# A change to a kernel

A Trainium2 kernel in raw Bass. Each change is traced through the code before it is run; then its result is given, and at the end why.

## The inputs

From the reference program:

~~~python
D_MODEL = 1024
BATCH = 1
SEQ = 256
DEPTH = 2
DEC_BATCH = 8
DEC_SEQ = 1
PAST_LEN = 2048
PAGE_SIZE = 128
MIX_WIDTH = D_MODEL
MLSTM_WIDTH = MIX_WIDTH // 2
POOL_WIDTH = MIX_WIDTH - MLSTM_WIDTH
MLSTM_HEADS = 4
HEAD_DIM = MLSTM_WIDTH // MLSTM_HEADS
MLSTM_CHUNK = 64
POOL_WINDOWS = (2, 4, 8, 16)
POOL_GROUPS = len(POOL_WINDOWS)
POOL_GROUP = POOL_WIDTH // POOL_GROUPS
POOL_BUF = max(POOL_WINDOWS) - 1
PROJ_WIDTH = 4 * MLSTM_WIDTH + POOL_WIDTH + 2 * MLSTM_HEADS
PEER_HEADS = 8
PEER_NKEYS = 128
PEER_EXPERTS = PEER_NKEYS * PEER_NKEYS
PEER_QDIM = 256
PEER_HALF = PEER_QDIM // 2
PEER_TOPK = 16
PEER_BLOCK = 128
PLE_DIM = 256
EPS = 1e-6
kernel_name = "hymba_mlstm_pool_peer_step"
_drawn_inputs = setup_inputs
def setup_inputs(seed: int = 0) -> dict:
    key = jax.random.key(seed)
    ks = jax.random.split(key, 24)
    f32 = jnp.float32
    nrm = lambda k, s, sc: jax.random.normal(k, s, f32) * sc
    b_gate = jnp.concatenate([nrm(ks[10], (DEPTH, MLSTM_HEADS), 0.1),
                              3.0 + nrm(ks[11], (DEPTH, MLSTM_HEADS), 0.1)], axis=-1)
    return {
        "x_prompt": nrm(ks[0], (BATCH, SEQ, D_MODEL), 1.0),
        "x_sample": nrm(ks[1], (DEC_BATCH, DEC_SEQ, D_MODEL), 1.0),
        "p_prompt": nrm(ks[2], (DEPTH, BATCH, SEQ, PLE_DIM), 1.0),
        "p_sample": nrm(ks[3], (DEPTH, DEC_BATCH, DEC_SEQ, PLE_DIM), 1.0),
        "state_C": nrm(ks[4], (DEPTH, DEC_BATCH, MLSTM_HEADS, HEAD_DIM, HEAD_DIM), 1.0),
        "state_n": nrm(ks[5], (DEPTH, DEC_BATCH, MLSTM_HEADS, HEAD_DIM), 1.0),
        "state_m": nrm(ks[6], (DEPTH, DEC_BATCH, MLSTM_HEADS), 0.5),
        "state_pool": nrm(ks[7], (DEPTH, DEC_BATCH, POOL_BUF, POOL_WIDTH), 1.0),
        "w_in": nrm(ks[8], (DEPTH, D_MODEL, PROJ_WIDTH), D_MODEL ** -0.5),
        "b_gate": b_gate,
        "mlstm_norm": 1.0 + nrm(ks[9], (DEPTH, MLSTM_WIDTH), 0.05),
        "w_pool": nrm(ks[12], (DEPTH, POOL_GROUPS, POOL_GROUP, POOL_GROUP), POOL_GROUP ** -0.5),
        "pool_scale": 1.0 + nrm(ks[13], (DEPTH, POOL_WIDTH), 0.05),
        "w_out": nrm(ks[14], (DEPTH, MIX_WIDTH, D_MODEL), MIX_WIDTH ** -0.5),
        "norm1": 1.0 + nrm(ks[15], (DEPTH, D_MODEL), 0.05),
        "norm2": 1.0 + nrm(ks[16], (DEPTH, D_MODEL), 0.05),
        "peer_wq": nrm(ks[17], (DEPTH, D_MODEL, PEER_HEADS * PEER_QDIM), D_MODEL ** -0.5),
        "peer_keys": nrm(ks[18], (DEPTH, 2, PEER_HEADS, PEER_NKEYS, PEER_HALF), PEER_HALF ** -0.5),
        "peer_u": nrm(ks[19], (DEPTH, PEER_EXPERTS, D_MODEL), D_MODEL ** -0.5),
        "peer_v": nrm(ks[20], (DEPTH, PEER_EXPERTS, D_MODEL), 0.1),
        "w_ple": nrm(ks[21], (DEPTH, PLE_DIM, D_MODEL), PLE_DIM ** -0.5),
        "w_gate": nrm(ks[22], (DEPTH, D_MODEL, D_MODEL), D_MODEL ** -0.5),
        "norm_f": 1.0 + nrm(ks[23], (D_MODEL,), 0.05),
    }
def setup_inputs(seed=0):
    import zlib
    import numpy as np
    out = dict(_drawn_inputs(seed))
    spreads = {}
    factors = {'mlstm_norm': 2.727, 'norm2': 4.615}
    for name, (base, spread) in spreads.items():
        noise = np.random.default_rng([zlib.crc32(name.encode()), seed]).standard_normal(out[name].shape)
        drawn = base * np.exp(spread * noise) if base else spread * noise
        out[name] = __import__('jax').numpy.asarray(drawn.astype(out[name].dtype))
    for name, factor in factors.items():
        out[name] = (out[name] * factor).astype(out[name].dtype)
    return out
~~~

## The kernel

This version passes the check below. Parts that the changes do not touch are left out, as marked.

~~~python
from contextlib import ExitStack
import concourse.bass as bass
import numpy as np
from concourse import mybir
F32 = mybir.dt.float32
U32 = mybir.dt.uint32
ALU = mybir.AluOpType
ACT = mybir.ActivationFunctionType
AX = mybir.AxisListType.X
DEPTH, SEQ, DEC, D = 2, 256, 8, 1024
HEADS, HD, POOLW = 4, 128, 512
WINDOWS = (2, 4, 8, 16)
TAIL = max(WINDOWS) - 1
PH, NKEYS, EXPERTS, TOPK = 8, 128, 16384, 16
# ... lines 15 to 23 left out
EARLY = sum(TOPK // 2 // (a + 1) for a in range(TOPK // 2))
# ... lines 25 to 30 left out
HALF = 2 * P
WRING = 3
BANKS = 5
# ... lines 34 to 42 left out
KIND = ["A", "B", "S", "A", "B", "S"]
PASS_TILES = [[0], [1, 2], [3], [4, 5]]
# ... lines 45 to 47 left out
PARTS = {"A": 2, "B": 2, "S": 1}
EACH = {kind: PAIRS // (P // n) for kind, n in TOKENS.items()}
# ... lines 50 to 53 left out
    for early in (True, False):
# ... lines 55 to 61 left out
FIRST = 4
# ... lines 63 to 74 left out
def stage_front(p):
    tiles = PASS_TILES[p]
    big, small = tiles[0], tiles[1:]
# ... lines 78 to 138 left out
    for j in (0, FIRST, 1, 2, 3) if p == 0 else range(4):
# ... lines 140 to 146 left out
        if (p, j) == (0, 1):
            add("weigh_keys", big)
        for t in tiles:
            add("match", t, j)
        if (p, j) == (0, 1):
            add("state", big)
        for h0, h1 in (((0, 1),) if j == 0 else ((1, 2),)) if p == 0 and j in (0, FIRST) else ((2 * j, 2 * j + 2),):
            add("rank", big, 2 * h0, 2 * h1)
            if p == 0:
                if h0:
                    add("lists", big, h0, h1)
                add("pairs", big, h0, h1)
                add("best", big, h0, h1)
                add("turn_index", big, h0, h1)
                add("soften", big, h0, h1)
                add("choose", big, h0, h1)
                add("turn_prob", big, h0, h1)
        if p and j % 2:
            add("lists", big, 2 * j - 2, 2 * j + 2)
            add("pairs", big, 2 * j - 2, 2 * j + 2)
            add("best", big, 2 * j - 2, 2 * j)
            add("best", big, 2 * j, 2 * j + 2)
    if p:
        add("turn_index", big, 0, PH)
        add("soften", big, 0, PH)
        add("choose", big, 0, PH)
        add("turn_prob", big, 0, PH)
    for t in small:
        add("rank", t, 0, 1)
        add("sources", t)
        add("pairs", t, 0, 1)
        add("best", t, 0, 1)
        add("soften", t, 0, 1)
        add("choose", t, 0, 1)
# ... lines 181 to 190 stand in the diff
    tiles = PASS_TILES[p]
    out = []
    if p == LAST:
        big, small = tiles
        out += [("embed", p)]
        for t in tiles:
            out += [("turn3", t)] + [("gate", p, j, h, t) for j in range(2) for h in range(2)]
            out += [("apply", t, 0), ("apply", t, 1), ("final", t), ("norm", t, "final")]
        return out
    for t in tiles:
        out.append(("turn3", t))
    for h in range(4):
        for t in tiles:
            out.append(("gate", p, h // 2, h % 2, t))
    out.append(("embed", p))
    if layer_of(tiles[0]) == DEPTH - 1:
        for t in tiles:
            out.append(("final", t))
        for t in tiles:
            out.append(("norm", t, "final"))
    return out
def gathers():
    return [(t, part, i) for p in range(4) for t in PASS_TILES[p] for part in range(PARTS[KIND[t]]) for i in range(EACH[KIND[t]])]
GATHERS = gathers()
PLACE = {g: n for n, g in enumerate(GATHERS)}
PARTS_IN_ORDER = [g[:2] for g in GATHERS if g[2] == 0]
def last_of(t, part):
    return PLACE[t, part, EACH[KIND[t]] - 1]
# ... lines 219 to 225 stand in the diff
def vals_line():
    out = []
    for g in GATHERS:
        out.append(("vals", *g))
        if g[2] + 1 == EACH[KIND[g[0]]]:
            out.append(("place", *g[:2]))
    return out
def head_of_gather(t, i):
    return 0 if KIND[t] == "S" else i // PER_HEAD
# ... lines 235 to 278 stand in the diff
OPENS = {"turn": 2, "turn2": 2, "turn3": 2, "gates": 1, "cum": 1, "spread": 1, "turn_qk": 2, "scores": 1, "turn_prod": 1, "values": 2,
         "state_args": 1, "state": 2, "sample_args": 1, "sample_read": 2, "sample_write": 2, "heads": 1, "pool_r": 1, "pool": 1,
# ... lines 281 to 287 stand in the diff
        return e[4]
    return PASS_TILES[e[1]][-1] if e[0] == "embed" else e[1]
def steps_of(e):
    stage, kind = e[0], KIND[tile_of(e)]
    out = SMALL[stage] if kind == "S" and stage in SMALL else STEPS[stage]
    if stage in DENSE and e[3] == 0:
        return out[:1]
    if stage == "query" and e[1] == 0 and e[2] in (0, FIRST):
        return tuple((engine, us / 2) for engine, us in out)
    if stage == "norm" and e[2] == "turn2":
        return out[:-1] + (("DVE", 2.9 if kind == "S" else 1.7),)
    if stage == "match" and kind == "S" and e[2] < 3:
        return (("PE", 0.0),)
    if stage == "values" and kind == "B":
        return (("PE", 2.4), ("ACT", 1.6), ("DVE", 1.0))
    if stage == "weigh":
        return (("DVE", 0.3), ("ACT", 2.0))
    if stage == "rank":
        return (("DVE", 0.4 + 1.2 * (e[3] - e[2])),)
    if stage == "best":
        return (("DVE", 1.0 + 2.5 * (e[3] - e[2])),)
    if e == ("pairs", 0, 0, 1):
        return (("DVE", 4.0),)
    if e == ("embed", LAST):
        return (("PE", 4.5), ("ACT", 1.8))
    return out
def opens(e):
    kind = KIND[tile_of(e)]
    if e[0] in DENSE:
        return 1 - e[3]
    if e[0] == "embed":
        return 2 * len(PASS_TILES[e[1]])
    if e[0] == "norm":
        return int(kind == "S")
    if e[0] in ("turn", "turn2", "turn3"):
        return 1 if kind == "S" else 2
    if e[0] == "match" and kind == "S":
# ... lines 325 to 327 left out
    if e[0] == "pairs" and e[1:3] == (0, 0) or e[0] == "place" and kind == "S":
        return 0
    return OPENS.get(e[0], 0)
def table_of(e):
    if e[0] == "project":
        return "sigmoid" if e[2:4] == (3, 1) else None
    if e[0] == "norm":
        return "sqrt" if KIND[e[1]] == "S" else None
    if e[0] == "gate" and not e[3] or e[0] in ("turn", "turn2", "final") and KIND[e[1]] == "S":
        return None
# ... lines 338 to 348 stand in the diff
            found.append(("state", t - 1))
        if stage == "turn3":
            found = [("place", t, PARTS[KIND[t]] - 1)]
        if stage == "apply":
            found.append(("gate", e[1] if e[1] < 0 else LAST, e[2], 1, t))
        out[e], last[stage, t] = found, e
    return out
class Line:
    def __init__(self, entries, after=()):
        self.entries, self.after = entries, after
        self.left = {engine: [(e, i) for e in entries for i, step in enumerate(steps_of(e)) if step[0] == engine] for engine in ("PE", "ACT", "DVE")}
        for queue in self.left.values():
            queue.reverse()
    def head(self, engine):
        if any(line.left[engine] for line in self.after) or not self.left[engine]:
            return None
        return self.left[engine][-1]
class Planner:
    def __init__(self, stage_order, ranked, lines):
        self.needs, self.ranked, self.lines = needs_of(stage_order), ranked, lines
# ... lines 369 to 374 stand in the diff
        self.landed, self.pool, self.dma = [], 0.0, 0.0
    def finish_of(self, e):
        return self.ended.get((e, len(steps_of(e)) - 1))
    def known(self, n, stage):
        t, part, i = GATHERS[n]
        e = ("turn_s", t) if KIND[t] == "S" else BATCHES[stage, t, head_of_gather(t, i)]
        return self.finish_of(e)
    def issue(self):
        while len(self.landed) < len(GATHERS):
            n = len(self.landed)
            ready = self.known(n, "turn_index")
            slot = self.finish_of(("vals", *GATHERS[n - RING])) if n >= RING else 0.0
# ... lines 387 to 393 stand in the diff
        return any(self.known(k, "turn_prob") is None for k in range(n, min(len(GATHERS), n + AHEAD)))
# ... lines 395 to 400 stand in the diff
            if nth:
                waits.append(self.ended.get((("dots", *PARTS_IN_ORDER[nth - 1], EACH[KIND[PARTS_IN_ORDER[nth - 1][0]]] - 1), 0)))
        if stage == "dots":
            n = PLACE[e[1:]]
            waits += [self.landed[n] if n < len(self.landed) else None, self.finish_of(("show", *e[1:3])), self.known(n, "turn_prob")]
        if stage == "vals":
            waits.append(self.finish_of(("dots", *e[1:])))
            nth = PARTS_IN_ORDER.index(e[1:3])
            if e[3] == 0 and nth:
                waits.append(self.ended.get((("place", *PARTS_IN_ORDER[nth - 1]), 0)))
        if stage == "place":
            waits.append(self.finish_of(("vals", *e[1:], EACH[KIND[t]] - 1)))
        if stage in DENSE + ("embed",) and half_key(e) != APART:
            n = self.halves.index(half_key(e)) if half_key(e) in self.halves else len(self.halves)
            if n >= WRING:
                waits.append(self.half_free[n - WRING] if n - WRING < len(self.half_free) else None)
# ... lines 417 to 428 stand in the diff
                if use >= BANKS:
                    if self.freed_at[use - BANKS] is None:
                        return None
                    at = max(at, self.freed_at[use - BANKS])
        return at
    def rank_of(self, line, e, short, dry):
        if line is self.ranked:
            return 0 if short else 3
        if e[0] in ("dots", "vals", "show", "place"):
            return 1 if dry else 3 if e[0] in ("show", "place") else 4
        return 2
    def plan(self):
        while True:
            self.issue()
# ... lines 443 to 449 stand in the diff
                    at = head and self.ready(*head)
                    if at is not None:
                        found.append((max(at, self.at[engine]), self.rank_of(line, head[0], short, dry), line, head))
                if not found:
                    continue
                soonest = min(f[0] for f in found)
                first = min((f for f in found if f[0] <= soonest + 0.2), key=lambda f: f[1])
                if best is None or first[0] < best[0]:
                    best = (first[0], engine, first[2], first[3])
            if best is None:
                break
            self.commit(*best)
        if any(line.left[engine] for line in self.lines for engine in self.at):
            raise ValueError([(line.left[engine][-1], engine) for line in self.lines for engine in self.at if line.left[engine]])
    def commit(self, begin, engine, line, head):
        e, i = head
        line.left[engine].pop()
        us = steps_of(e)[i][1]
        if engine == "PE":
            if begin - self.at["PE"] > COLD_AFTER:
# ... lines 470 to 478 left out
        if engine == "ACT":
# ... lines 480 to 484 left out
        self.at[engine] = self.ended[e, i] = end
        self.order[engine].append(e)
        if engine == "PE" or e not in self.begun:
# ... lines 488 to 492 left out
        if engine == "PE" and e[0] in DENSE + ("embed",):
            if half_key(e) not in self.halves:
                self.halves.append(half_key(e))
            if e[:3] != ("query", 0, 0) and (e[0] == "embed" or tile_of(e) == PASS_TILES[e[1]][-1]):
                start = max(self.half_dma - 1.0, end + 1.0)
                self.half_dma = start + (SHARED if self.dma > start else ALONE)
                self.dma = max(self.dma, start) + ROW
                self.half_free.append(self.half_dma)
BATCHES = {}
def make_schedule():
    first, second = stage_front(0), stage_front(1)
    alone = [e for e in second if tile_of(e) == 1 or e[0] in ("turn", "norm", "gates", "forget", "project")]
    alone = alone[:next(i for i, e in enumerate(alone) if e[0] == "mix")]
    others = [e for e in second if e not in alone]
    ready = 1 + first.index(("turn_prob", 0, 0, 1))
    early, rest = first[:ready], first[ready:]
    third, fourth, closing = stage_back(0) + stage_front(2), stage_back(1) + stage_front(3), stage_back(2) + stage_back(3)
    stages = first + alone + others + third + fourth + closing
    for e in stages:
        if e[0] in ("turn_index", "turn_prob"):
            BATCHES.update({(e[0], e[1], h): e for h in range(e[2], e[3])})
    silent = [e for e in stages if e[0] == "layer"]
    lines = [Line([e for e in early if e not in silent])]
# ... lines 516 to 523 stand in the diff
    for e in silent:
        planner.begun[e] = planner.begun[stages[stages.index(e) + 1]]
    every = silent + stages + dots_line() + vals_line()
    seen, entries = set(), []
    for e in every:
        if e not in seen:
            seen.add(e)
            entries.append(e)
    return sorted(entries, key=lambda e: planner.begun[e]), planner.order, planner
# ... lines 533 to 540 left out
def chosen_by(tile, head):
    n = 0
    for e in SCHEDULE:
        n += e[0] == ("choose" if KIND[tile_of(e)] == "S" else "best") if e[0] in ("best", "choose") else 0
# ... lines 545 to 548 left out
    return chosen_by(tile, (1 if KIND[tile] == "S" else PH) - 1)
def roots(stage, tile, lanes=True):
    n = 0
    for e in SCHEDULE:
        n += (lanes or KIND[e[1]] != "S") if e[0] == "norm" else 0
        if e == ("norm", tile, stage):
# ... lines 555 to 559 left out
    return sum(KIND[t] != "S" for t in range(tile + 1))
# ... lines 561 to 571 left out
    return 1 + [e[1] for e in SCHEDULE if e[0] == "norm" and e[2] == "final"].index(tile)
# ... lines 573 to 576 left out
def build(nc, a):
    with ExitStack() as ctx:
# ... lines 579 to 585 left out
        keys = sb("keys", P, 2 * PH, NKEYS)
        gain2 = sb("gain2", P, D + HALF)
# ... lines 588 to 597 left out
        w_pool = sb("w_pool", P, 4, P)
# ... lines 599 to 613 left out
        state = sb("state", P, HEADS, HD + 1)
# ... lines 615 to 621 left out
        match = scratch[:, 0:2048]
# ... lines 623 to 634 left out
        last = sb("last_mb", P, 8)
# ... lines 636 to 660 left out
        index = {t: sb(f"index_{t}", P, PARTS[t], EACH[t], dt=U32) for t in "ABS"}
        share = {t: sb(f"share_{t}", P, PARTS[t], EACH[t]) for t in "ABS"}
        dots = {t: sb(f"dots_{t}", P, PARTS[t], EACH[t]) for t in "ABS"}
# ... lines 664 to 674 left out
        layer_in, emb_in, states_in = sem("layer_in"), sem("emb_in"), sem("states_in")
# ... lines 676 to 719 left out
        def _(pe):
# ... lines 721 to 774 left out
            def turn(t):
# ... lines 776 to 783 left out
            def norm(t, stage):
                if KIND[t] != "S":
                    return
                pe.wait_ge(squared, 2 * layer_of(t) + ("turn", "turn2", "final").index(stage) + 1)
                ps = opened("norm", t, stage)
                closed(pe.matmul(ps[:, 0:1], const("lane_sum"), squares[:, :], start=True, stop=True), "norm", t, stage)
            def gates(t):
# ... lines 791 to 805 left out
            def project(p, j, h, t):
# ... lines 807 to 813 left out
            def spread(t):
                pe.wait_ge(lead_diag, count(("cum",), ("cum", t)))
# ... lines 816 to 852 left out
            def state_args(t):
                pe.wait_ge(decay_args, count(("spread",), ("spread", t)))
                ps = opened("last", t)
                closed(pe.matmul(ps[:, 0:8], const("ident")[:, P - 1:P].to_broadcast([P, P]), mb[:, :], start=True, stop=True), "last", t)
            def state_update(t):
                pe.wait_ge(k_weighted, count(("state",), ("state", t)))
# ... lines 859 to 878 left out
            def sample_write(t, b):
# ... lines 880 to 885 left out
            def heads(t):
# ... lines 887 to 917 left out
            def pool(t):
                m = ROWS[KIND[t]]
                emptied(pe, "pool_r", t)
                pe.wait_ge(layer_in, 48 * (layer_of(t) + 1))
# ... lines 922 to 926 left out
            def mix(p, j, h, t):
                dense("mix", p, j, h, t, ("heads", t), ("pool_z", t))
            def turn2(t):
                turn_rows("turn2", t, [("mix", t, 0), ("mix", t, 1)])
            def query(p, j, h, t):
                dense("query", p, j, h, t, *turned_parts("turn2", t))
            def turn_pq(t, j):
# ... lines 934 to 941 left out
            def match_keys(t, j):
                kind = KIND[t]
                emptied(pe, "turn_pq", t, j)
                if j == 0:
                    pe.wait_ge(layer_in, 48 * (layer_of(t) + 1))
# ... lines 947 to 957 left out
            def lists(t, h0, h1):
                m = 2 * TOPK * (h1 - h0)
                pe.wait_ge(lists_ready, count(("lists",), ("lists", t, h0, h1)))
# ... lines 961 to 964 left out
            def pairs(t, h0, h1):
# ... lines 966 to 992 left out
            def turn_index(t, h0, h1):
                pe.wait_ge(index_ready, chosen_by(t, h1 - 1))
                by_token("turn_index", chosen, t, h0, h1)
            def turn_prob(t, h0, h1):
# ... lines 997 to 1005 left out
            def show(t, part):
# ... lines 1007 to 1042 left out
            def place(t, part):
                if KIND[t] == "S":
                    return
                pe.wait_ge(acc_read, PARTS_IN_ORDER.index((t, part)) + 1)
# ... lines 1047 to 1050 left out
            def turn3(t):
                if KIND[t] == "S":
                    pe.wait_ge(acc_read, PARTS_IN_ORDER.index((t, 0)) + 1)
# ... lines 1054 to 1057 left out
            def gate(p, j, h, t):
                dense("gate", p, j, h, t, *turned_parts("turn3", t))
            def embed(p):
# ... lines 1061 to 1074 left out
            do = {"turn": turn, "norm": norm, "gates": gates, "project": project, "cum": cumulate, "spread": spread,
# ... lines 1076 to 1079 left out
                  "embed": embed, "turn_index": turn_index, "turn_prob": turn_prob, "turn_s": turn_s, "show": show,
                  "vals": vals, "place": place}
            for e in ORDER["PE"]:
# ... lines 1083 to 1102 left out
        def _(sp):
            ahead = AT["eps"][0] + 1
            sp.dma_start(consts[:, 0:ahead], a["consts"][:, 0:ahead]).then_inc(ident_in, 16)
            sp.dma_start(x["A"][:, :], a["x"][0:P, :]).then_inc(x_in, 16)
            sp.dma_start(cols[:, :, :].rearrange("p l n -> p (l n)"), a["cols"]).then_inc(cols_in, 16)
            def load_rest():
                sp.dma_start(consts[:, ahead:], a["consts"][:, ahead:]).then_inc(consts_in, 16)
            def load_small():
                sp.dma_start(w_gates[:, :, :, :].rearrange("p l c n -> p (l c n)"), a["w_gates"]).then_inc(small_in, 16)
                sp.dma_start(b_gates[:, :, :].rearrange("p l n -> p (l n)"), a["b_gates"]).then_inc(small_in, 16)
                sp.dma_start(m_s[:, :], a["m_s"]).then_inc(small_in, 16)
# ... lines 1114 to 1119 stand in the diff
                    sp.wait_ge(index_ready, last_chosen(5))
                    sp.wait_ge(samples_stored, 16 * DEPTH)
                    sp.dma_start(scratch[:, 0:4 * BLOCK], a["w"][DEPTH - 1, half_index(e)]).then_inc(last_half_in, 16)
                    return
                if n >= WRING:
                    old = HALVES_IN_ORDER[n - WRING]
                    last_tile = PASS_TILES[old[1]][-1]
                    if old[0] == "embed" or old[3] == 1:
                        name = ("embed", last_tile, 1) if old[0] == "embed" else (old[0], last_tile, old[2])
                        name = ("query", 0, FIRST) if name == ("query", 0, 0) else name
                        sp.wait_ge(bank_full[use[name][0]], use[name][1] + 1)
                    else:
                        sp.wait_ge(half_used, sum(f[0] != "embed" and f[3] == 0 for f in HALVES_IN_ORDER[:n - WRING + 1]))
                layer = layer_of(PASS_TILES[e[1]][0])
                sp.dma_start(wring[:, n % WRING].rearrange("p c n -> p (c n)"),
                             a["w"][layer, half_index(e)]).then_inc(half_in[n % WRING], 16)
# ... lines 1136 to 1141 left out
            for at, e in enumerate(SCHEDULE):
                while loaded < len(HALVES_IN_ORDER):
                    coming = HALVES_IN_ORDER[loaded]
                    if HALF_OF.get(e[:4]) != loaded and (coming == APART or LAST_USE[loaded - WRING] >= at):
                        break
                    load_half(coming)
                    loaded += 1
                if e[0] == "layer":
# ... lines 1150 to 1160 stand in the diff
                    sp.dma_start(scratch[:, 0:STATES], a["c_s"][layer]).then_inc(states_in, 16)
                    sp.dma_start(pool_buf[:, :], a["pool_buf"][layer]).then_inc(states_in, 16)
                    sp.dma_start(a["out_pool_s"][layer], a["pool_old"][layer, :, 1:TAIL, :]).then_inc(stored, 16)
                if e[0] == "state" and KIND[e[1]] == "B":
                    layer = layer_of(e[1])
                    sp.wait_ge(state_written, count(("state",), e))
                    sp.dma_start(a["out_c_p"][layer], state[:, :, :].rearrange("p h e -> p (h e)")).then_inc(prompt_stored, 16)
                    sp.dma_start(a["out_m_p"][layer:layer + 1, :], m_prev[0:1, :]).then_inc(prompt_stored, 16)
                if e[0] == "sample_write" and e[2] == DEC - 1:
                    layer = layer_of(e[1])
                    sp.wait_ge(sample_state, layer + 1)
                    emptied(sp, "project", e[1], 4)
                    sp.dma_start(a["out_sample"][layer], scratch[:, :]).then_inc(samples_stored, 16)
                if e[0] == "pool" and KIND[e[1]] == "B":
                    emptied(sp, "project", e[1], 4)
                    sp.dma_start(a["out_pool_p"][layer_of(e[1])], u_in["B"][P - TAIL:P, :]).then_inc(prompt_stored, 16)
                if e == ("embed", LAST) or e[0] == "gate" and e[1] != LAST and e[2:] == (0, 0, PASS_TILES[e[1]][0]):
                    p, layer = e[1], layer_of(PASS_TILES[e[1]][0])
                    lo, n = ((0, P), (P, P + LANE))[p % 2]
                    if p:
                        b, i = use[("embed", PASS_TILES[p - 1][-1], 1)]
                        sp.wait_ge(bank_full[b], i + 1)
                    sp.dma_start(emb[:, :, 0:n], a["emb"][layer, :, :, lo:lo + n]).then_inc(emb_in, 16)
                if e == ("turn3", 3):
                    sp.wait_ge(index_ready, last_chosen(5))
                    sp.dma_start(gain2[:, :], a["gain"][DEPTH]).then_inc(layer_in, 16)
                if e[0] == "norm" and e[2] == "final":
# ... lines 1188 to 1212 left out
        def _(act):
# ... lines 1214 to 1224 left out
            def norm(t, stage):
# ... lines 1226 to 1232 left out
            def turn(t):
# ... lines 1234 to 1241 left out
            def gates(t):
# ... lines 1243 to 1246 left out
            def project(p, j, h, t):
# ... lines 1248 to 1250 left out
                if j == 0:
                    act.wait_ge(inv_ready, roots("turn", t))
# ... lines 1253 to 1270 left out
            def weigh(t):
                act.wait_ge(decay_args, count(("spread",), ("spread", t)))
# ... lines 1273 to 1293 left out
            def state_args(t):
                act.wait_ge(args2_ready, count(("state",), ("state", t)))
# ... lines 1296 to 1307 left out
            def turn2(t):
# ... lines 1309 to 1311 left out
            def query(p, j, h, t):
# ... lines 1313 to 1315 left out
                if j == 0:
                    act.wait_ge(inv_ready, roots("turn2", t))
# ... lines 1318 to 1321 left out
            def turn_pq(t, j):
# ... lines 1323 to 1341 left out
            def lists(t, h0, h1):
# ... lines 1343 to 1346 left out
            def pairs(t, h0, h1):
# ... lines 1348 to 1373 left out
            def place(t, part):
# ... lines 1375 to 1382 left out
            def turn3(t):
# ... lines 1384 to 1389 left out
            def gate(p, j, h, t):
# ... lines 1391 to 1397 left out
            def embed(p):
# ... lines 1399 to 1407 left out
            def final(t):
# ... lines 1409 to 1419 left out
        def _(dve):
# ... lines 1421 to 1439 left out
            def turn(t):
# ... lines 1441 to 1443 left out
            def norm(t, stage):
# ... lines 1445 to 1447 left out
                if stage == "turn2":
                    dve.wait_ge(layer_in, 48 * (layer_of(t) + 1))
                    scaled = dve.scalar_tensor_tensor(xn[kind][:, :], x[kind][:, :], inv2[kind][:, 0:1], gains,
# ... lines 1451 to 1456 left out
                if stage == "final":
                    dve.wait_ge(layer_in, 16 * (3 * DEPTH + 1))
                    after(dve.scalar_tensor_tensor(x[kind][:, :], x[kind][:, :], inv2[kind][:, 0:1], gains,
                                                   ALU.mult, ALU.mult), x_final)
            def gates(t):
# ... lines 1462 to 1468 left out
                forget = g8[kind][:, n:2 * n]
                after(dve.scalar_tensor_tensor(ga[kind][:, :], forget, -1.0, forget, ALU.mult, ALU.max), gate_abs)
            def forget_gate(t):
                kind, n = KIND[t], 1 if KIND[t] == "S" else HEADS
                forget = g8[kind][:, n:2 * n]
# ... lines 1474 to 1479 left out
                free(dve.tensor_copy(mb[:, 4:8], ps[:, 0:4]), "cum", t)
# ... lines 1481 to 1483 left out
            def spread(t):
# ... lines 1485 to 1519 left out
                free(dve.tensor_copy(last[:, :], ps[:, 0:8]), "last", t)
# ... lines 1521 to 1528 left out
            def weigh_keys(t):
                dve.wait_ge(exps2_ready, count(("state",), ("state", t)))
# ... lines 1531 to 1548 left out
            def sample_args_of(t):
                layer = layer_of(t)
# ... lines 1551 to 1553 left out
                step(dve.tensor_tensor(args1[:, 0:1], lf["S"][:, :], m_s[:, layer:layer + 1], ALU.add))
# ... lines 1555 to 1571 left out
                step(dve.scalar_tensor_tensor(squares_s[:, 0:HD], q["S"][:, :], 1.0, k["S"][:, :], ALU.mult, ALU.mult,
                                              accum_out=qk_s[:, :]))
                step(dve.tensor_scalar(k["S"][:, :], k["S"][:, :], exps1[:, 1:2], None, ALU.mult))
                dve.tensor_tensor(v_own, down(v["S"][:, :], HEADS), across(const("head_lane"), HD + 1), ALU.mult)
                after(dve.tensor_tensor(k_own, down(k["S"][:, :], DEC), across(const("own_lane"), HD), ALU.mult), sample_k)
                step(dve.tensor_tensor(qk_s[:, :], qk_s[:, :], exps1[:, 1:2], ALU.mult))
                step(dve.tensor_scalar(inter_s, v["S"][:, :], qk_s[:, :], None, ALU.mult))
            def sample_num(t):
# ... lines 1580 to 1583 left out
            def sample_write(t, b):
# ... lines 1585 to 1625 left out
                    after(dve.scalar_tensor_tensor(hs, hs, h_inv[:, 0:1], o["S"][:, :], ALU.mult, ALU.mult), heads_ready)
# ... lines 1627 to 1630 left out
            def heads(t):
# ... lines 1632 to 1640 left out
            def mix(p, j, h, t):
# ... lines 1642 to 1645 left out
                free(dve.tensor_tensor(part, part, full("mix", t, j)[:, 0:n], ALU.add), "mix", t, j)
            def turn2(t):
# ... lines 1648 to 1669 left out
            def rank(t, i0, i1):
# ... lines 1671 to 1676 left out
            def sources(t):
                after(dve.tensor_copy(top_f[:, 0, :], top_i[:, 0, :]), pair_src)
            def lists(t, h0, h1):
# ... lines 1680 to 1684 left out
            def pairs(t, h0, h1):
# ... lines 1686 to 1688 left out
                    free(dve.tensor_copy(pair_s[:, :, :], ps[0:64, 0:64].rearrange("p (c k) -> p c k", c=4)), "pairs", t)
# ... lines 1690 to 1699 left out
                for dst, s0, s1 in ((sums, v0, v1), (codes, b0, i1)):
                    at = 0
# ... lines 1702 to 1715 left out
            def find_best(t, h0, h1):
# ... lines 1717 to 1721 left out
                early = onehot[0:m, 0:n, 0:half * EARLY].rearrange("p h (k c) -> p h k c", c=EARLY)
                late = onehot[0:m, 0:n, half * EARLY:HOT].rearrange("p h (k c) -> p h k c", c=CANDS)
                place = const("place", m).rearrange("p (a b c) -> p a b c", a=1, b=1)
# ... lines 1725 to 1732 left out
                for hot, width, k in ((early, EARLY, slice(0, half)), (late, CANDS, slice(half, TOPK))):
                    dve.wait_ge(vector_step, coded - (1 if width == EARLY else 0))
                    found = dve.tensor_reduce(chosen[0:m, h0:h1, k], hot, AX.X, ALU.add)
# ... lines 1736 to 1767 left out
            def turn_index(t, h0, h1):
                from_turn("turn_index", index, t, h0, h1)
            def turn_prob(t, h0, h1):
# ... lines 1771 to 1773 left out
                step(dve.tensor_copy(share["S"][:, 0, :], ps[:, DEC:2 * DEC]))
                free(dve.tensor_copy(index["S"][:, 0, :], ps[:, 0:DEC]), "turn_s", t)
            def take_dots(t, part, i):
                kind, n = KIND[t], PLACE[t, part, i]
                if i == 0:
                    dve.wait_ge(xn_shown, PARTS_IN_ORDER.index((t, part)) + 1)
                dve.wait_ge(row_in[n % RING], 16 * (n // RING + 1))
                u = rows[:, n % RING, 0:D].rearrange("p (c n) -> p c n", c=2)
                dve.scalar_tensor_tensor(u, u, 1.0, shown[:, :, :], ALU.mult, ALU.mult,
                                         accum_out=dots[kind][:, part, i:i + 1]).then_inc(u_used, 1)
            def place(t, part):
                if KIND[t] == "S":
                    dve.wait_ge(v_used, last_of(t, part) + 1)
                    after(dve.tensor_tensor(x["S"][:, :], x["S"][:, :], acc[:, 0:HALF], ALU.add), acc_read)
# ... lines 1788 to 1792 left out
                    free(dve.tensor_tensor(of_x, of_x, ps[mine, :], ALU.add), "place", t, part, c)
            def apply(t, j):
# ... lines 1795 to 1801 left out
            def embed(p):
# ... lines 1803 to 1808 left out
                        free(dve.tensor_tensor(sig, sig, ps[:, 0:n], ALU.mult), "embed", t, j)
# ... lines 1810 to 1863 left out
def layout(i):
# ... lines 1865 to 1882 left out
    gain = np.concatenate([f["norm2"], f["norm_f"][None]])
# ... lines 1884 to 1933 left out
~~~

## The check

Each version is built for the chip and then run in the instruction-level simulator with its race detector on. The run must end, and the outputs must be finite and agree with the reference within bounds. A version can fail by a data race, a semaphore race, a deadlock, NaN or inf, wrong values, a read of memory that it has not written, or a refusal by the build. The simulator fills memory that was never written with NaN and refuses most reads of bytes that still belong to an earlier tile.

## Change 1, to the kernel above

~~~diff
--- before.py
+++ after.py
@@ -181,10 +181,15 @@
         add("turn_s", t)
     if p == 0:
         early = [("query", 0, FIRST, h, big) for h in range(2)]
-        early += [("turn_pq", big, FIRST), ("match", big, FIRST)] + [("query", 0, 1, h, big) for h in range(2)]
-        out = [e for e in out if e not in early]
+        early += [("turn_pq", big, FIRST), ("match", big, FIRST), ("query", 0, 1, 0, big)]
+        after = [("show", big, 0), ("query", 0, 1, 1, big)]
+        out = [e for e in out if e not in early + after]
         at = out.index(("rank", big, 0, 2))
         out[at:at] = early
+        at = out.index(("turn_index", big, 0, 1)) + 1
+        out[at:at] = after[:1]
+        at = out.index(("turn_prob", big, 0, 1)) + 1
+        out[at:at] = after[1:]
     return out
 LAST = len(PASS_TILES) - 1
 def stage_back(p):
@@ -219,7 +224,7 @@
 def dots_line():
     out = []
     for g in GATHERS:
-        if g[2] == 0:
+        if g[2] == 0 and g[:2] != PARTS_IN_ORDER[0]:
             out.append(("show", *g[:2]))
         out.append(("dots", *g))
     return out
@@ -235,44 +240,45 @@
 STEPS = {
     "layer": (), "turn": (("PE", 1.4), ("DVE", 1.4), ("ACT", 1.0)),
     "norm": (("DVE", 0.4),), "gates": (("PE", 1.8), ("DVE", 0.3), ("ACT", 1.2)), "forget": (("DVE", 0.2),),
-    "project": (("PE", 3.4), ("ACT", 0.7)), "cum": (("PE", 0.4), ("DVE", 1.1)), "spread": (("PE", 0.9), ("DVE", 1.7)),
+    "project": (("PE", 3.55), ("ACT", 0.7)), "cum": (("PE", 0.4), ("DVE", 1.1)), "spread": (("PE", 0.9), ("DVE", 1.7)),
     "weigh": (("ACT", 1.6), ("DVE", 0.3), ("ACT", 0.4)), "turn_qk": (("PE", 1.4), ("ACT", 1.3)),
     "scores": (("PE", 1.0), ("DVE", 0.7)), "turn_prod": (("PE", 0.8), ("ACT", 0.7)), "values": (("PE", 1.2), ("DVE", 1.0)),
     "state_args": (("PE", 0.4), ("DVE", 0.7), ("ACT", 0.4)), "norm_heads": (("DVE", 3.6), ("ACT", 0.6)),
     "scale_heads": (("DVE", 0.9),), "weigh_keys": (("DVE", 0.8),), "pool_r": (("PE", 1.6), ("ACT", 0.7)), "pool": (("PE", 1.0), ("DVE", 0.7)),
-    "heads": (("PE", 0.8), ("DVE", 0.7)), "state": (("PE", 1.2), ("DVE", 1.3)), "mix": (("PE", 3.4), ("DVE", 0.8)),
-    "turn2": (("PE", 1.4), ("DVE", 1.4), ("ACT", 1.0)), "query": (("PE", 3.4), ("ACT", 0.7)),
+    "heads": (("PE", 0.8), ("DVE", 0.7)), "state": (("PE", 1.2), ("DVE", 1.3)), "mix": (("PE", 3.55), ("DVE", 0.8)),
+    "turn2": (("PE", 1.4), ("DVE", 1.4), ("ACT", 1.0)), "query": (("PE", 3.55), ("ACT", 0.7)),
     "turn_pq": (("PE", 0.6), ("ACT", 0.7)), "match": (("PE", 1.0), ("ACT", 0.7)), "rank": (("DVE", 5.0),),
     "lists": (("DVE", 0.3), ("PE", 0.6), ("ACT", 0.4)), "pairs": (("PE", 0.9), ("ACT", 0.5)), "best": (("DVE", 5.8),), "soften": (("DVE", 0.4), ("ACT", 0.5)), "choose": (("DVE", 0.8),),
     "turn_index": (("PE", 0.5), ("DVE", 0.3)), "turn_prob": (("PE", 0.5), ("DVE", 0.3)),
-    "turn3": (("PE", 1.4), ("ACT", 1.2)), "gate": (("PE", 3.4), ("ACT", 0.8)), "embed": (("PE", 4.5), ("DVE", 3.4)),
-    "final": (("ACT", 1.7),), "apply": (("DVE", 1.4),), "show": (("PE", 1.8),), "dots": (("DVE", 1.25), ("ACT", 0.9)),
+    "turn3": (("PE", 1.4), ("ACT", 1.2)), "gate": (("PE", 3.55), ("ACT", 0.8)), "embed": (("PE", 4.5), ("DVE", 3.4)),
+    "final": (("ACT", 1.7),), "apply": (("DVE", 1.4),), "show": (("PE", 1.8),), "dots": (("DVE", 1.29), ("ACT", 0.95)),
     "vals": (("PE", 1.1),), "place": (("ACT", 0.7), ("PE", 1.8), ("DVE", 1.3))}
 SMALL = {
     "turn": (("PE", 0.4), ("DVE", 0.4), ("ACT", 0.4)), "norm": (("PE", 0.3), ("ACT", 0.5), ("DVE", 0.3)),
-    "gates": (("PE", 0.6), ("DVE", 0.2), ("ACT", 1.2)), "project": (("PE", 1.0), ("ACT", 0.3)),
+    "gates": (("PE", 0.6), ("DVE", 0.2), ("ACT", 1.2)), "project": (("PE", 1.1), ("ACT", 0.3)),
     "sample_args": (("PE", 0.3), ("DVE", 0.6), ("ACT", 0.5)), "sample_read": (("DVE", 3.4), ("PE", 1.2)),
-    "sample_num": (("DVE", 0.5),), "sample_write": (("PE", 0.6), ("DVE", 1.4)),
+    "sample_num": (("DVE", 0.5),), "sample_write": (("PE", 0.6), ("DVE", 1.6)),
     "norm_heads": (("DVE", 1.0), ("ACT", 0.6)), "scale_heads": (("DVE", 0.4),),
     "heads": (("PE", 0.3), ("DVE", 0.3)), "pool_r": (("PE", 0.6), ("ACT", 0.3)), "pool": (("PE", 0.6), ("DVE", 0.3)),
-    "mix": (("PE", 1.0), ("DVE", 0.3)), "turn2": (("PE", 0.4), ("DVE", 0.4), ("ACT", 0.4)),
-    "query": (("PE", 1.0), ("ACT", 0.3)), "turn_pq": (("PE", 0.3), ("ACT", 0.4)), "match": (("PE", 0.8), ("ACT", 0.2)),
+    "mix": (("PE", 1.1), ("DVE", 0.3)), "turn2": (("PE", 0.4), ("DVE", 0.4), ("ACT", 0.4)),
+    "query": (("PE", 1.1), ("ACT", 0.3)), "turn_pq": (("PE", 0.3), ("ACT", 0.4)), "match": (("PE", 0.8), ("ACT", 0.2)),
     "sources": (("DVE", 0.2),), "pairs": (("PE", 0.5), ("DVE", 2.2)), "choose": (("DVE", 1.2),),
     "turn_s": (("PE", 0.4), ("DVE", 0.4)),
-    "turn3": (("PE", 0.4), ("ACT", 0.4)), "gate": (("PE", 1.0), ("ACT", 0.3)), "place": (("DVE", 0.4),),
+    "turn3": (("PE", 0.4), ("ACT", 0.4)), "gate": (("PE", 1.3), ("ACT", 0.3)), "place": (("DVE", 0.4),),
     "vals": (("PE", 0.5),)}
 NEEDS = {
-    "norm": ("turn", "turn2", "final"), "gates": ("turn", "norm"), "forget": ("gates",), "project": ("turn", "norm"), "cum": ("forget",), "spread": ("cum",),
+    "norm": ("turn", "turn2", "final"), "gates": ("turn",), "forget": ("gates",), "project": ("turn",), "cum": ("forget",), "spread": ("cum",),
     "weigh": ("spread",), "turn_qk": ("project",), "scores": ("turn_qk", "weigh"), "turn_prod": ("scores",),
     "values": ("turn_prod", "project"), "state_args": ("spread",), "norm_heads": ("values", "sample_num"),
     "scale_heads": ("norm_heads",), "sample_num": ("sample_read",),
     "weigh_keys": ("state_args",), "heads": ("scale_heads",), "pool": ("pool_r",), "state": ("weigh_keys",),
     "sample_args": ("project", "forget"), "sample_read": ("sample_args",), "sample_write": ("sample_read",), "mix": ("heads", "pool"), "turn2": ("mix",),
-    "query": ("turn2", "norm"), "turn_pq": ("query",), "match": ("turn_pq",), "rank": ("match",), "sources": ("rank",), "lists": ("rank",), "pairs": ("lists", "sources"),
+    "query": ("turn2",), "turn_pq": ("query",), "match": ("turn_pq",), "rank": ("match",), "sources": ("rank",), "lists": ("rank",), "pairs": ("lists", "sources"),
     "best": ("pairs",), "soften": ("best",), "choose": ("soften",), "turn_index": ("best",), "turn_prob": ("choose",), "turn_s": ("choose",), "dots": ("show",), "show": ("norm", "dots"),
     "place": ("vals",), "turn3": ("place",), "gate": ("turn3",), "embed": ("gate",),
     "apply": ("gate", "embed"), "final": ("embed", "apply")}
 ROW, ALONE, SHARED, ISSUE, FLIGHT, SIGNAL, TABLE = 2.47, 3.5, 5.0, 1.25, 2.7, 0.1, 1.3
+THIN, SPARSE = 2.0, 2.75
 COLD_AFTER, COLD_FOR = 1.0, 3.4
 TABLES = {"turn": "sqrt", "turn2": "sqrt", "gates": "log", "weigh": "exp", "state_args": "exp", "sample_args": "exp", "norm_heads": "sqrt",
           "soften": "exp", "gate": "sigmoid", "final": "sqrt", "dots": "gelu"}
@@ -281,7 +287,7 @@
          "turn_pq": 1, "match": 1, "lists": 1, "pairs": 1, "turn_index": 1, "turn_prob": 1, "turn_s": 1, "place": 2}
 DENSE = ("project", "mix", "query", "gate")
 RANKING = ("rank", "sources", "lists", "pairs", "best", "soften", "choose", "turn_index", "turn_prob")
-AHEAD, RUNWAY = 8, 7.0
+AHEAD, RUNWAY = 8, {"PE": 12.0, "ACT": 15.0, "DVE": 15.0}
 APART = ("gate", LAST, 1, 1)
 def tile_of(e):
     if e[0] in DENSE:
@@ -338,11 +344,14 @@
     return TABLES.get(e[0])
 def needs_of(order):
     last, out = {}, {}
+    norms = [e for e in order if e[0] == "norm"]
     for e in order:
         stage, t = e[0], tile_of(e)
         found = [last[n, t] for n in NEEDS.get(stage, ()) if (n, t) in last]
         if stage == "rank":
             found = [("match", t, 3 if KIND[t] == "S" else match_of(t, e[2]))]
+        if stage == "norm" and KIND[t] == "S":
+            found.append(norms[norms.index(e) - 1])
         if stage == "turn" and t >= 3:
             found = [("embed", next(p for p in range(4) if t - 3 in PASS_TILES[p]))]
         if stage == "values" and KIND[t] == "B":
@@ -369,6 +378,7 @@
         self.at = {"PE": 0.0, "ACT": 0.0, "DVE": 0.0}
         self.ended, self.order = {}, {"PE": [], "ACT": [], "DVE": []}
         self.begun = {}
+        self.norms = [e for e in stage_order if e[0] == "norm"]
         self.cold, self.table = 0.0, None
         self.bank_of, self.freed_at = {}, []
         self.halves, self.half_free, self.half_dma = [], [], WRING * ALONE
@@ -387,7 +397,7 @@
             if ready is None or slot is None:
                 return
             self.pool = max(self.pool, ready, slot) + ISSUE
-            self.dma = max(self.dma, self.pool + FLIGHT) + ROW
+            self.dma = max(self.dma, self.pool + FLIGHT) + (ROW if self.dma > self.pool + FLIGHT + THIN else SPARSE)
             self.landed.append(self.dma)
     def short_of_heads(self):
         n = len(self.landed)
@@ -395,6 +405,8 @@
     def start_of(self, e):
         stage, t = e[0], tile_of(e)
         waits = [self.finish_of(n) for n in self.needs.get(e, ())]
+        if stage == "final":
+            waits.append(self.scale_of(e))
         if stage == "show":
             nth = PARTS_IN_ORDER.index(e[1:])
             waits.append(self.finish_of(("norm", t, "turn2")))
@@ -417,12 +429,26 @@
             else:
                 waits.append(ALONE * (n + 1))
         return None if None in waits else max(waits, default=0.0)
+    def scale_of(self, e):
+        t = tile_of(e)
+        if e[0] in ("project", "gates"):
+            return self.finish_of(("norm", t, "turn"))
+        if e[0] == "query":
+            return self.finish_of(("norm", t, "turn2"))
+        if e[0] in ("turn", "turn2", "final") and KIND[t] != "S":
+            n = self.norms.index(("norm", t, e[0]))
+            return self.finish_of(self.norms[n - 1]) if n else 0.0
+        return 0.0
     def ready(self, e, i):
         at = self.start_of(e) if i == 0 else self.ended.get((e, i - 1))
         if at is None:
             return None
         if i:
             at += SIGNAL
+            scaled = self.scale_of(e)
+            if scaled is None:
+                return None
+            at = max(at, scaled + SIGNAL)
         if steps_of(e)[i][0] == "PE":
             first = len(self.freed_at)
             for use in range(first, first + opens(e)):
@@ -443,7 +469,7 @@
             short, best = self.short_of_heads(), None
             now = min(self.at.values())
             for engine in self.at:
-                dry = self.dma - self.at[engine] < RUNWAY
+                dry = self.dma - self.at[engine] < RUNWAY[engine]
                 found = []
                 for line in self.lines:
                     head = line.head(engine)
@@ -516,8 +542,11 @@
     lines += [Line([e for e in rest if e not in silent and e[0] not in RANKING] + alone, lines[:1]),
               Line([e for e in rest if e[0] in RANKING], lines[:1])]
     ranked = lines[-1]
+    last = [e for e in closing if e[0] != "embed" and tile_of(e) == PASS_TILES[LAST][-1]]
+    closing = [e for e in closing if e not in last]
     for part in (others, third, fourth, closing):
         lines.append(Line([e for e in part if e not in silent], tuple(lines[1:])))
+    lines.append(Line(last, lines[-1].after))
     lines += [Line(dots_line()), Line(vals_line())]
     planner = Planner(stages, ranked, lines)
     planner.plan()
@@ -1114,6 +1143,11 @@
             def load_tiles():
                 sp.dma_start(x["B"][:, :], a["x"][P:SEQ, :]).then_inc(x_rest_in, 16)
                 sp.dma_start(x["S"][:, :], a["x_s"]).then_inc(x_rest_in, 16)
+            def load_pool(layer):
+                sp.dma_start(gain2[:, :], a["gain"][layer]).then_inc(layer_in, 16)
+                sp.dma_start(w_pool[:, :, :].rearrange("p g n -> p (g n)"), a["w_pool"][layer]).then_inc(layer_in, 16)
+            def load_keys(layer):
+                sp.dma_start(keys[:, :, :].rearrange("p a b -> p (a b)"), a["keys"][layer]).then_inc(layer_in, 16)
             def load_half(e):
                 n = HALF_OF[e]
                 if e == APART:
@@ -1150,11 +1184,15 @@
                     layer = e[1]
                     if layer:
                         sp.wait_ge(index_ready, last_chosen(2))
-                    sp.dma_start(keys[:, :, :].rearrange("p a b -> p (a b)"), a["keys"][layer]).then_inc(layer_in, 16)
-                    sp.dma_start(gain2[:, :], a["gain"][layer]).then_inc(layer_in, 16)
-                    sp.dma_start(w_pool[:, :, :].rearrange("p g n -> p (g n)"), a["w_pool"][layer]).then_inc(layer_in, 16)
-                    if layer == 0:
-                        load_tiles()
+                    if layer:
+                        load_pool(layer)
+                        load_keys(layer)
+                if e == ("project", 0, 1, 1, 0):
+                    load_pool(0)
+                if e == ("project", 0, 2, 1, 0):
+                    load_keys(0)
+                if e == ("project", 0, 4, 0, 0):
+                    load_tiles()
                 if e[0] == "project" and e[2:4] == (4, 1) and KIND[e[4]] == "S":
                     layer = layer_of(e[4])
                     sp.wait_ge(index_ready, last_chosen(e[4] - 2))
~~~

### Trace

1. Hunks in order.
   - `stage_front`: `("query",0,1,1,big)` moves behind `turn_prob(0,0,1)`, and `("show",big,0)` enters behind `turn_index(0,0,1)`.
   - `dots_line` drops that one `show`.
   - `STEPS`/`SMALL` get new times. `NEEDS` drops `norm` from gates, project and query. New constants are `THIN`, `SPARSE` and a `RUNWAY` dict.
   - `needs_of` chains each S norm to the previous norm. `scale_of` adds planner waits.
   - `make_schedule` gives tile 5's closing stages their own line.
   - SP: keys, gain2, w_pool and the x tiles are issued at different places (semaphores `layer_in`, `x_rest_in`).

2. Split query. `("query",0,1,0,0)` opens one bank (`1 - e[3]`), and h=1 opens none. Does the half-finished sum lose its bank? Between the two, `pairs(0,0,1)` opens 0, `turn_index` 1 and `turn_prob` 1. The ring has `BANKS = 5`, and `ready` returns None when `freed_at[use - BANKS]` is None. A ranking stage behind `turn_prob(0,0,1)` that would need the held bank stalls in the plan, while h=1 needs no new bank and goes on. The Trainium skill's PSUM page says `first_mm` clears only the bank and quadrants written, so matmuls in other banks leave the sum intact. Closed.

3. Weight halves for that query. `ready = 1 + first.index(("turn_prob",0,0,1))` puts h=0 in `early` and h=1 at the head of `rest`, on a line blocked until `early` is done. PE order stays h=0, then h=1. For a half in slot n % 3, SP waits for the old user: `half_used` for h=0, `bank_full` for h=1. The loop loads ahead only if `LAST_USE[loaded - WRING] < at`, or at the stage that needs it. No SP wait therefore precedes the stage that satisfies it.

4. Early `show`. Is `("show",0,0)` planned twice or never? `dots_line` skips exactly `PARTS_IN_ORDER[0] == (0,0)`; the stage line has it once, and `every` removes repeats. `start_of` gives nth = 0 and waits for `("norm",0,"turn2")`, which lies earlier in `early`. `take_dots` waits on `xn_shown` with index 0 + 1 = 1, still the first show on PE. The next show is in `dots_line` behind dots of part 0. Its PE body is left out, but its place is still after the norm and before its dots.

5. Layer-0 loads. Three DMAs add 16 each: `load_pool(0)` two at `("project",0,1,1,0)`, `load_keys(0)` one at `("project",0,2,1,0)`. Sum 48. Readers wait for `48 * (layer_of(t) + 1)` = 48 in `pool`, in `match_keys` at j == 0 and in the turn2 norm. Only the complete total satisfies these, so the order of the three does not matter. `("match",0,4)` has no wait of its own; it stands after `("match",0,0)` on PE, because `early` is inserted before `rank(0,0,2)`, which follows match 0. Closed.

6. Can SP reach those loads? The first reader, `pool` of tile 0, is needed for mix, after projection. Before `project(0,2,1)` SP has only half waits, met by earlier PE projects that need x, cols and consts. For the x tiles, `load_tiles()` comes at `("project",0,4,0,0)`. Tiles 1 and 2 turn on the line behind `lines[:1]`, so every engine finishes `early` first, and `early` contains the projections. `x_rest_in` gets the same two increments.

7. Layer 1. `wait_ge(index_ready, last_chosen(2))` stands before both helpers, so keys, gain2 and w_pool keep their guard. Total goes 48 → 96; then gain at `("turn3",3)` gives 112, and the final norm waits for `16 * (3*2 + 1)` = 112. Closed.

8. Dropping `norm` from `NEEDS`. Does project or query use an unready scale? PE takes the turned rows; the ACT bodies keep `act.wait_ge(inv_ready, roots(...))` for j == 0, and later j follow on ACT. For gates, `ready` with i > 0 returns None until `scale_of` has the norm's end, so DVE places norm before gates. The gates bodies are left out in part; this order is the one the plan gives.

9. `roots` counts norms in `SCHEDULE`, sorted by `begun`, while DVE increments in its own order. Can the two differ? An S norm begins on PE, so a large tile's norm might slip in before its DVE step. Large: norm needs its turn, turn2 or final, whose later step (or start, for final) waits for the previous norm. S: `norms[norms.index(e) - 1]` is appended. First trip: norm turn 0 has n = 0 and gets 0.0. Middle: turn 1, then S turn 2 waits for it, then turn2 1 waits for turn 2. Last: final 3, final 4, final 5. The chain is total and follows line order, so no cycle arises in the plan.

10. Tile 5's separate line. `lines[-1].after` is the closing line's tuple, so tile 5 can pass tile 4. `tile_of(("embed",3))` is 5, but embed is excluded and stays in `closing`. Does a half get overwritten while tile 4 still needs it? A half's release is tied to tile 5. In the last pass embed's half is used before 0,0, then 0,1, then 1,0 by tile 4; 1,0 reuses embed's slot, and 1,1 goes to `scratch` (`APART`). No last-pass gate half is reused, so release by tile 5 guards nothing that tile 4 could lose.

11. Could counts over gates differ in that line? Tile 5's turn3 needs place 5, which follows the dots and vals of tile 4 in `GATHERS` order, while tile 4's stages become ready earlier. Near-ties go to the earlier line, because `min` keeps the first. The bodies of apply on DVE and of gate and final on ACT are left out; a swap there would depend on planned times. `apply 5` needs embed 3 and its own gates; final norms are chained. Some risk stays, with no failing line.

12. Cost constants. `RUNWAY[engine]` has all three keys of `self.at`. `THIN` and `SPARSE` only move planned times. No allocation changes, and no operand is new.

13. Weighing. The riskiest change is order against counts, from the early PE work and tile 5's line; the norm chain of step 9 closes the main count, and the full 48 on `layer_in` closes the split loads. Remaining risk lies in counted stages whose bodies are left out. The forecast is that the version passes.

Verdict before the run: it passes the check (chance of passing: 83 in 100).

### Result

The version passed the check. It also gave the right result on a Trainium2 chip.

## Why change 1 passed

A near version deadlocked:

~~~text
DeadlockException: Deadlock detected!
simulate(): machine quiescent with 10 timeline(s) still parked — deadlock:
  Core 0: ACT waits for DVE, DVE waits for ACT.
  Core 0: ACT is stuck at I-7355 (Activation, kernel.py:1253): inv_ready (Sem145) is 2 and must be >= 3. DVE I-12113 (TensorScalarPtr, kernel.py:1468) would add 1, but comes 1 instruction after I-12111, where DVE is stuck; 12 more instructions would add to it.
  Core 0: DVE is stuck at I-12111 (Reciprocal, kernel.py:1467): root_ready (Sem169) is 2 and must be >= 3. ACT I-7355 (Activation, kernel.py:1253) would add 1, but ACT is stuck at it; 7 more instructions would add to it.
[cut]
~~~

From that version to this one:

~~~diff
--- before.py
+++ after.py
@@ -345,4 +345,5 @@
 def needs_of(order):
     last, out = {}, {}
+    norms = [e for e in order if e[0] == "norm"]
     for e in order:
         stage, t = e[0], tile_of(e)
@@ -350,4 +351,6 @@
         if stage == "rank":
             found = [("match", t, 3 if KIND[t] == "S" else match_of(t, e[2]))]
+        if stage == "norm" and KIND[t] == "S":
+            found.append(norms[norms.index(e) - 1])
         if stage == "turn" and t >= 3:
             found = [("embed", next(p for p in range(4) if t - 3 in PASS_TILES[p]))]
@@ -376,4 +379,5 @@
         self.ended, self.order = {}, {"PE": [], "ACT": [], "DVE": []}
         self.begun = {}
+        self.norms = [e for e in stage_order if e[0] == "norm"]
         self.cold, self.table = 0.0, None
         self.bank_of, self.freed_at = {}, []
@@ -402,4 +406,6 @@
         stage, t = e[0], tile_of(e)
         waits = [self.finish_of(n) for n in self.needs.get(e, ())]
+        if stage == "final":
+            waits.append(self.scale_of(e))
         if stage == "show":
             nth = PARTS_IN_ORDER.index(e[1:])
@@ -430,4 +436,7 @@
         if e[0] == "query":
             return self.finish_of(("norm", t, "turn2"))
+        if e[0] in ("turn", "turn2", "final") and KIND[t] != "S":
+            n = self.norms.index(("norm", t, e[0]))
+            return self.finish_of(self.norms[n - 1]) if n else 0.0
         return 0.0
     def ready(self, e, i):
@@ -440,5 +449,5 @@
             if scaled is None:
                 return None
-            at = max(at, scaled)
+            at = max(at, scaled + SIGNAL)
         if steps_of(e)[i][0] == "PE":
             first = len(self.freed_at)
~~~

The easiest break was the order of norms across engines. Removing `norm` from `NEEDS` and adding parallel lines gives the planner more freedom, while `roots` numbers norms by their place in `SCHEDULE`. The waits built on those numbers hold only if ACT takes the roots and DVE the inversions in that order.

The passing version fixes one chain. A big tile's `turn` or `turn2` step with i > 0 waits for the previous norm through `scale_of`; `final` waits at its start; an S norm gets `found.append(norms[norms.index(e) - 1])`.

The near version lacks exactly this chain. ACT was at I-7355, which needs `inv_ready` >= 3 with 2 present. DVE was at I-12111, which needs `root_ready` >= 3 with 2 present; the next to add to it is I-7355, where ACT is stuck, and the message counts 7 more that would add. ACT therefore had a root that presumes three inversions while only two roots had been made: likely a later norm's root placed before the third one's. The message does not name the norms; one of them is likely the small tile's.

The rule comes from the code's counts and the message: where the targets are places in `SCHEDULE`, engines that exchange counted semaphores must take the counted items in the order of `SCHEDULE`. The added `SIGNAL` only shifts planned times by 0.1 and enforces no order between norms. The simulator and the chip run both passed.

The trace in hindsight. The forecast was right. Step 9 decided it: it asked whether `roots` and the engine orders could differ, and closed that with the three parts that the near version lacks. The recount holds: `layer_in` goes to 48 with three DMAs, 96 after layer 1 and 112 with the last gain, equal to 16 * 7; in step 10 the 1,0 half reuses embed's slot with a ring of 3. Steps 4, 8 and 11 leaned on left-out bodies, and step 3's claim about SP waits was argued rather than traced. The passing run settles these doubts for this schedule only.

To carry over. When a planner change drops a dependency or adds parallel lines, list every semaphore whose target is a count over the schedule and check that each engine on both sides takes the counted items in the schedule's order. Here a chain over all norms, big tiles included, is what ensures it.
